# A change to a kernel

A Trainium2 kernel in Tile. Each change is traced through the code before it is run; then its result is given, and at the end why.

## The inputs

From the reference program:

~~~python
D_MODEL = 1024
BATCH = 1
SEQ = 1024
DEPTH = 1
GRID_W = 64
N_HEADS = 8
N_KV_HEADS = 2
HEAD_DIM = 64
ROPE_THETA = 10000.0
Q_BLOCK = 128
SSD_D_INNER = 1024
SSD_HEAD_DIM = 64
SSD_N_HEADS = SSD_D_INNER // SSD_HEAD_DIM
SSD_GROUPS = 2
SSD_HEADS_PER_GROUP = SSD_N_HEADS // SSD_GROUPS
SSD_D_STATE = 128
SSD_CONV_W = 5
SSD_CHUNK = 128
PEER_HEADS = 8
PEER_N_KEYS = 128
PEER_N_EXPERTS = PEER_N_KEYS * PEER_N_KEYS
PEER_D_QUERY = 256
PEER_D_HALF = PEER_D_QUERY // 2
PEER_TOPK = 16
PEER_TOKEN_BLOCK = 128
N_BRANCH = 2
EPS = 1e-6
ATT_Q_W = N_HEADS * HEAD_DIM
ATT_KV_W = N_KV_HEADS * HEAD_DIM
SSD_XBC_W = SSD_D_INNER + 2 * SSD_GROUPS * SSD_D_STATE
GATE_W = N_BRANCH * D_MODEL
IN_W = ATT_Q_W + 2 * ATT_KV_W + SSD_D_INNER + SSD_XBC_W + 2 * SSD_N_HEADS + GATE_W
kernel_name = 'hybrid_gqa_ssd_peer_encoder_block'
~~~

The reference program's inputs, by name, type and shape:

~~~text
x: float32 [1, 1024, 1024]
c: float32 [1, 1024]
ada_w: float32 [1, 1024, 6144]
ada_b: float32 [1, 6144]
norm1_w: float32 [1, 1024]
w_in: float32 [1, 1024, 5408]
q_gain: float32 [1, 64]
k_gain: float32 [1, 64]
conv_w: float32 [1, 5, 1536]
conv_b: float32 [1, 1536]
dt_bias_f: float32 [1, 16]
dt_bias_b: float32 [1, 16]
a_log_f: float32 [1, 16]
a_log_b: float32 [1, 16]
d_skip: float32 [1, 16]
ssd_norm_w: float32 [1, 1024]
w_attn_up: float32 [1, 512, 1024]
w_ssd_up: float32 [1, 1024, 1024]
w_out: float32 [1, 1024, 1024]
norm2_w: float32 [1, 1024]
peer_w_query: float32 [1, 1024, 2048]
peer_keys1: float32 [1, 8, 128, 128]
peer_keys2: float32 [1, 8, 128, 128]
peer_u: float32 [1, 16384, 1024]
peer_v: float32 [1, 16384, 1024]
final_norm_w: float32 [1024]
~~~

## The kernel

This version passes the check below. Parts that the changes do not touch are left out, as marked.

~~~python
from collections import deque
from contextlib import ExitStack
import numpy as np
import concourse.bass as bass
import concourse.tile as tile
from concourse import mybir
from concourse._compat import with_exitstack
F32 = mybir.dt.float32
FR = mybir.dt.float32r
BF = mybir.dt.bfloat16
I32 = mybir.dt.int32
U32 = mybir.dt.uint32
AF = mybir.ActivationFunctionType
OP = mybir.AluOpType
AX = mybir.AxisListType
PSUM = bass.MemoryType.PSUM
D = 1024
S = 1024
TB = 384
NT = S // 128
NB = -(-TB // 128)
TA = S - TB
TQ = NB * 128
CUTS = [(0, TQ), (TQ, (S - TQ) // 2), (TQ + (S - TQ) // 2, (S - TQ) // 2)]
EPS = 1e-6
NEG = -3.0e38
EG = 3
NPARK = 66
BSTEP = 3
FSTEP = 2
NROW = 6
NACC = 1
ROUTE = 2.0
QPOOL = 0
RSTEPS = 18
LEAD = 0.0
HRATE = 0.6
GTB = 1
PB = 7
NGA = 4
GB = 3
HOLD = 8
NAT = 8
GRATE = 0.4
RATE = 0.42
WR = 3
SB = 3
NSTG = 4
WH = 2
WL = 2
VB = 3
M0 = 2
TBLK = max(w for w in range(4, 65, 4) if TA % w == 0)
C_ADAB, C_N1, C_N2, C_FN, C_SN, C_CW, C_CB, C_DS, C_QG, C_KG = 0, 48, 56, 64, 72, 80, 140, 152, 160, 161
N_COLS = 162
K_ID, K_SEL, K_ONE, K_FOLD, N_KA = 0, 128, 640, 768, 832
K_BSEL, K_QSEL, N_KN, K_HSEL, K_U, K_L, K_GT, K_LT, N_KB = 0, 32, 544, 544, 1568, 1696, 1824, 1952, 2080
K_IO, K_I50, N_KR = 0, 128, 178
PARKED = [c for c in range(128) if (c + 1) * NPARK // 128 > c * NPARK // 128]
PAIRS = [(a, b) for a in range(16) for b in range(16) if (a + 1) * (b + 1) <= 16]
LENS = [16 // (a + 1) for a in range(16)]
STARTS = [sum(LENS[:a]) for a in range(16)]
NCAND = len(PAIRS)
def constants():
    p = np.arange(128)
    ka = np.zeros((128, N_KA), np.float32)
    ka[:, K_ID:K_ID + 128] = np.eye(128)
    for i in range(4):
        ka[32 * i, K_SEL + 128 * i:K_SEL + 128 * (i + 1)] = 1.0
    ka[:, K_ONE:K_ONE + 128] = 1.0
    ka[p, K_FOLD + p % 64] = 1.0
    kb = np.zeros((128, N_KB), np.float32)
    kb[p, K_BSEL + p // 64] = 1.0
    for j in range(8):
        for s in range(2):
            kb[2 * j + s, K_HSEL + 128 * j + 64 * s:K_HSEL + 128 * j + 64 * s + 64] = 1.0
    for i in range(4):
        for s in range(2):
            kb[32 * i + s, K_QSEL + 128 * i + 64 * s:K_QSEL + 128 * i + 64 * s + 64] = 1.0
    kb[:, K_U:K_U + 128] = p[:, None] <= p[None, :]
    kb[:, K_L:K_L + 128] = p[:, None] >= p[None, :]
    kb[:, K_GT:K_GT + 128] = p[:, None] > p[None, :]
    kb[:, K_LT:K_LT + 128] = p[:, None] < p[None, :]
    kr = np.zeros((128, N_KR), np.float32)
    kr[:, K_IO:K_IO + 128] = p[None, :]
    kr[:, K_I50:K_I50 + NCAND] = np.arange(NCAND)[None, :]
    return {"ka": ka, "kb": kb, "kr": kr}
def rope_tables():
    inv = (np.float32(10000.0) ** (-np.arange(0, 32, 2, dtype=np.float32) / np.float32(32))).astype(np.float32)
    t = np.arange(S)
    row, col = (t // 64).astype(np.float32), (t % 64).astype(np.float32)
    tab = np.zeros((2, 128, S), np.float32)
    for p in range(128):
        d = p % 64
        ang = (row if d < 32 else col) * inv[d % 16]
        tab[0, p] = np.cos(ang)
        tab[1, p] = np.sin(ang) * (-1.0 if d % 32 < 16 else 1.0)
    return tab
@with_exitstack
def block(ctx, tc, A, out, dbg=None):
    nc = tc.nc
    dbg = dbg or {}
    V, ACT, PE, POOL = nc.vector, nc.scalar, nc.tensor, nc.gpsimd
    def dump(name, i, ap):
        if name in dbg:
            nc.sync.dma_start(dbg[name][i], ap)
    def pool(name, side="left", space=None):
        kw = {"space": space} if space is not None else {"side": side}
        return tc.alloc_tile_pool(name=name, bufs=1, reuse_waits="tile", **kw)
    dram = ctx.enter_context(tc.tile_pool(name="dram", bufs=1, space=bass.MemoryType.DRAM))
    const = ctx.enter_context(tc.tile_pool(name="const", bufs=1))
    ka = const.tile([128, N_KA], F32, name="ka")
    nc.sync.dma_start(ka, A["ka"])
    cols = const.tile([128, N_COLS], F32, name="cols")
    nc.sync.dma_start(cols, A["cols"])
    rows = const.tile([128, 64], F32, name="rows")
    nc.sync.dma_start(rows, A["rows"].to_broadcast([128, 64]))
    mod = const.tile([128, 48], F32, name="mod")
    A1 = const.tile([128, 8], F32, name="A1")
    A2 = const.tile([128, 8], F32, name="A2")
    ident = ka[:, K_ID:K_ID + 128]
    one = ka[:, K_ONE:K_ONE + 128]
    def scratch(shape, name):
        return dram.tile(shape, F32, name=name)
    z_d = scratch([128, 8, S], "z_d")
    g_d = scratch([16, 128, S], "g_d")
    xs_d = scratch([128, 12, S], "xs_d")
    sb_d = scratch([7, 128, D], "sb_d")
    y_d = scratch([128, 8, S], "y_d")
    att_d = scratch([128, 4, S], "att_d")
    x1_d = scratch([128, 8, S], "x1_d")
    a_d = scratch([NPARK, 128, TA], "a_d")
    G_d = scratch([128, TA // TBLK, 128, TBLK], "G_d")
    def manual(*engines):
        m = tc.manual_schedule(engines={getattr(mybir.EngineType, e) for e in engines})
        m.__enter__()
        return lambda: m.__exit__(None, None, None)
    def f32(t):
        return t.bitcast(F32)
    def v2(ap):
        return ap.rearrange("p (s w) -> p s w", s=2)
    def split(src, hi, lo, eng=None):
        ACT.copy(hi, src)
        (eng or POOL).tensor_tensor(lo, src, f32(hi), op=OP.subtract)
    wp = pool("wp")
    def weights(src, kd, eng=None):
        hi = wp.tile([128, 8, 128], FR, name="wh", bufs=WH)
        lo = wp.tile([128, 8, 128], FR, name="wl", bufs=WL)
        for k in range(0, kd, 4):
            raw = wp.tile([128, 4, 128], F32, name="wr", bufs=WR)
            nc.sync.dma_start(raw, src[:, k:k + 4])
            split(raw, hi[:, k:k + 4], lo[:, k:k + 4], eng)
        return hi, lo
    def mm3(o, w, x, first, last):
        (wh, wl), (xh, xl) = w, x
        PE.matmul(o, lhsT=wh, rhs=xh, start=first, stop=False)
        PE.matmul(o, lhsT=wh, rhs=xl, start=False, stop=False)
        PE.matmul(o, lhsT=wl, rhs=xh, start=False, stop=last)
    def sums(sq, acc, n, first, last, sel=None):
        q = n // 4
        for i in range(4):
            PE.matmul(acc[32 * i:32 * i + 32, :q], lhsT=one[:, 0:32] if sel is None else sel,
                      rhs=sq[:, i * q:(i + 1) * q], start=first, stop=last)
    def rstd(p, acc, n, scale, bufs=1):
        q = n // 4
        t, r, w = (p.tile([128, q], F32, name=f"rstd{i}_{q}", bufs=bufs) for i in range(3))
        V.tensor_scalar(t, acc[:, :q], scale, EPS, op0=OP.mult, op1=OP.add)
        ACT.activation(r, t, AF.Sqrt)
        V.reciprocal(r, r)
        for _ in range(2):
            V.tensor_tensor(w, r, r, op=OP.mult)
            V.scalar_tensor_tensor(w, w, -0.5, t, op0=OP.mult, op1=OP.mult)
            V.scalar_tensor_tensor(r, w, 1.5, r, op0=OP.add, op1=OP.mult)
        return r
    def rbcast(o, rs, n, sel=None):
        q = n // 4
        w = n if n <= 512 else n // 2
        for i in range(4):
            s, at = divmod(i * q, w)
            dst = o[:, s, at:at + q] if n > 512 else o[:, at:at + q]
            PE.matmul(dst, lhsT=(ka[:, K_SEL + 128 * i:K_SEL + 128 * (i + 1)] if sel is None else sel[:, 128 * i:128 * (i + 1)]),
                      rhs=rs, start=True, stop=True, skip_group_check=True)
        return o if n > 512 else o[:, :n]
    psA = pool("psA", space=PSUM)
    def P2():
        return psA.tile([128, 2, 512], F32, name="pa", bufs=3)
    def P1():
        return psA.tile([128, 512], F32, name="pb", bufs=2)
    hp = pool("hp", "right")
    hh = hp.tile([128, 8, S], FR, name="hh")
    hl = hp.tile([128, 8, S], FR, name="hl")
    p0 = pool("p0")
    def ada(i0, i1, new, cs):
        for i in range(i0, i1):
            at = new()
            nc.sync.dma_start(at, A["adaT"][i])
            V.scalar_tensor_tensor(at, at, 1.0, cs, op0=OP.mult, op1=OP.mult, accum_out=mod[:, i:i + 1])
        V.tensor_add(mod[:, i0:i1], mod[:, i0:i1], cols[:, C_ADAB + i0:C_ADAB + i1])
    def condition(cs):
        nc.sync.dma_start(cs, A["cv"].to_broadcast([128, D]))
        ACT.activation(cs, cs, AF.Silu)
        return cs
    def at_tile():
        return p0.tile([128, D], F32, name="at", bufs=NAT)
    done = manual("DVE", "Pool", "Activation")
    cs = condition(p0.tile([128, D], F32, name="cs"))
    def shift_scale(m):
        ada(m, m + 1, at_tile, cs)
        ada(8 + m, 9 + m, at_tile, cs)
        V.scalar_tensor_tensor(A1[:, m:m + 1], mod[:, 8 + m:9 + m], 1.0, cols[:, C_N1 + m:C_N1 + m + 1], op0=OP.add, op1=OP.mult)
    for m in range(2):
        shift_scale(m)
    xt = p0.tile([128, 8, S], F32, name="xt")
    for m in range(8):
        nc.sync.dma_start(xt[:, m], A["xT"][:, m])
    FIRST = (4, 0, 1)
    acc = P1()
    for m in range(8):
        sq = p0.tile([128, S], F32, name="sq", bufs=2)
        ACT.activation(sq, xt[:, m], AF.Square)
        sums(sq, acc, S, m == 0, m == 7)
    raws = [p0.tile([128, 8, 128], F32, name="w3r", bufs=2) for _ in range(2)]
    for m, raw in zip(FIRST[1:], raws):
        nc.sync.dma_start(raw, A["wi"][m])
    r = rstd(p0, acc, S, 1.0 / D)
    W3 = [weights(A["wi"][FIRST[0]], 8)]
    for raw in raws:
        W3.append([p0.tile([128, 8, 128], FR, name=n, bufs=2) for n in ("w3h", "w3l")])
        split(raw, *W3[-1])
    rb = p0.tile([128, S], F32, name="rb")
    ACT.copy(v2(rb), rbcast(P2(), r, S))
    O3 = [P2() for _ in FIRST]
    for m in range(8):
        (POOL if m > 1 else V).tensor_tensor(xt[:, m], xt[:, m], rb, op=OP.mult)
    for m in range(8):
        t = xt[:, m]
        ACT.activation(t, t, AF.Identity, bias=mod[:, m:m + 1], scale=A1[:, m:m + 1])
        split(t, hh[:, m], hl[:, m], V)
        for (wh, wl), o in zip(W3, O3):
            for j in range(2):
                js = slice(j * 512, (j + 1) * 512)
# ... lines 242 to 246 left out
    def w_in(m, dest):
        wh, wl = weights(A["wi"][m], 8)
        for j in range(2):
            o = dest(j)
            for kd in range(8):
                js = slice(j * 512, (j + 1) * 512)
                mm3(o, (wh[:, kd], wl[:, kd]), (hh[:, kd, js], hl[:, kd, js]), kd == 0, kd == 7)
            yield j, o
    pq = pool("pq", "right")
    qs = [pq.tile([128, S], FR, name=f"qs{h}") for h in range(8)]
    kh = [pq.tile([128, S], FR, name=f"kh{h}") for h in range(2)]
    kl = [pq.tile([128, S], FR, name=f"kl{h}") for h in range(2)]
    vs = pq.tile([128, 8, 2, 2, 64], FR, name="vs")
    pr = pool("pr")
    kb = pr.tile([128, N_KN], F32, name="kb")
    nc.sync.dma_start(kb, A["kb"][:, :N_KN])
    cos = pr.tile([128, S], F32, name="cos")
    sin = pr.tile([128, S], F32, name="sin")
    nc.sync.dma_start(cos, A["rope"][0])
    nc.sync.dma_start(sin, A["rope"][1])
    def raw_tile(m):
        raw = pr.tile([128, S], F32, name="raw", bufs=5)
        o = P2()
        for j, oj in w_in(m, lambda j: o[:, j]):
            ACT.copy(raw[:, j * 512:(j + 1) * 512], oj)
        return raw
    def norms(m, raw):
        sq = pr.tile([128, S], F32, name="sq")
        ACT.activation(sq, raw, AF.Square)
        acc = P1()
        sums(sq, acc, S, True, True, kb[:, K_BSEL:K_BSEL + 32])
        return m, raw, rstd(pr, acc, S, 1.0 / 64, 3)
    def values_of(raw):
        o = P2()
        for b in range(8):
            PE.transpose(o[:, b // 4, (b % 4) * 128:(b % 4 + 1) * 128], raw[:, b * 128:(b + 1) * 128], ident)
        ov = o.rearrange("p s (b k d) -> p (s b) k d", b=4, k=2)
        ACT.copy(vs[:, :, :, 0, :], ov)
        V.tensor_tensor(vs[:, :, :, 1, :], ov, f32(vs)[:, :, :, 0, :], op=OP.subtract)
    def heads(m, raw, r):
        rb = rbcast(P2(), r, S, kb[:, K_QSEL:K_QSEL + 512])
        g = cols[:, C_KG:C_KG + 1] if m == 4 else cols[:, C_QG:C_QG + 1]
        V.scalar_tensor_tensor(v2(raw), v2(raw), g, rb, op0=OP.mult, op1=OP.mult)
        sw = pr.tile([128, S], F32, name="sw")
# ... lines 291 to 296 left out
        if m < 4:
# ... lines 298 to 301 left out
            V.tensor_tensor(f[0:64], b, f32(f)[64:128], op=OP.subtract)
        else:
            for g, src in ((0, a), (1, b)):
                own = f32(kh[g])[g * 64:g * 64 + 64]
# ... lines 306 to 310 left out
    for m, o in zip(FIRST, O3):
        raw = pr.tile([128, S], F32, name="raw", bufs=5)
# ... lines 313 to 331 left out
    dr = drp.tile([32, S], F32, name="dr")
    pc = pool("pc")
    half = pc.tile([128, 12], F32, name="half")
    V.tensor_scalar(half, cols[:, C_CB:C_CB + 12], 0.5, None, op0=OP.mult)
    def conv_tiles():
        for m in (8, 9, 10, 11, 12, 0, 1, 2, 3, 4, 5, 6, 7):
            if m == 12:
                for j, o in w_in(18, lambda j: psB.tile([128, 512], F32, name="w", bufs=1)):
# ... lines 340 to 342 left out
            pad = pc.tile([128, S + 4], F32, name="pad")
            POOL.memset(pad[:, 0:2], 0.0)
            POOL.memset(pad[:, S + 2:S + 4], 0.0)
            for j, o in w_in(6 + m, lambda j: psB.tile([128, 512], F32, name="w", bufs=1)):
                ACT.copy(pad[:, 2 + j * 512:2 + (j + 1) * 512], o)
            cv = pc.tile([128, S], F32, name="cv", bufs=2)
            for k in range(5):
                w = cols[:, C_CW + 5 * m + k:C_CW + 5 * m + k + 1]
                if k == 0:
                    V.tensor_scalar(cv, pad[:, 0:S], w, None, op0=OP.mult)
                else:
                    V.scalar_tensor_tensor(cv, pad[:, k:k + S], w, cv, op0=OP.mult, op1=OP.add)
            th = pc.tile([128, S], F32, name="th")
# ... lines 356 to 360 left out
    def probabilities(g, qb):
        for r in range(4):
            h = 4 * g + r
            o = psB.tile([128, 2, 512], F32, name="s", bufs=2)
# ... lines 365 to 368 left out
            st = pt.tile([128, 4], F32, name="st", bufs=6)
            V.tensor_reduce(st[:, 0:1], o, axis=AX.XY, op=OP.max)
            V.tensor_scalar(st[:, 1:2], st[:, 0:1], -0.125, None, op0=OP.mult)
            p = pt.tile([128, S], F32, name="p", bufs=PB)
# ... lines 373 to 376 left out
    def values(g, qb, P):
        oo = psB.tile([128, 512], F32, name="oo")
        for sb in range(8):
            tp = psB.tile([128, 512], F32, name="tp", bufs=2)
            for r in range(4):
                PE.transpose(tp[:, r * 128:(r + 1) * 128], P[r][:, sb * 128:(sb + 1) * 128], ident)
            th = pt.tile([128, 512], FR, name="th", bufs=2)
            tl = pt.tile([128, 512], FR, name="tl", bufs=2)
            split(tp, th, tl, V)
            w = vs[:, sb, g].rearrange("p a d -> p (a d)")
            PE.matmul(oo, lhsT=w, rhs=th, start=(sb == 0), stop=False)
            PE.matmul(oo, lhsT=w, rhs=tl, start=False, stop=(sb == 7))
            yield
        low = pt.tile([64, 512], F32, name="low")
        ACT.copy(low, oo[64:128, :])
        at = pt.tile([128, 2, 128], F32, name="at")
# ... lines 393 to 396 left out
    def gate_tiles():
        for m in range(24 - NGA, 24):
            t = pc.tile([128, S], F32, name="cv", bufs=2)
            for j, o in w_in(19 + m, lambda j: psB.tile([128, 512], F32, name="w", bufs=1)):
                ACT.copy(t[:, j * 512:(j + 1) * 512], o)
            nc.sync.dma_start(g_d[m - 8], t)
            yield
    def columns():
        yield from conv_tiles()
        yield from gate_tiles()
    conv = columns()
    vals = iter(())
    for g in range(2):
        for qb in range(8):
            P = []
# ... lines 412 to 429 left out
    def C2():
        return psC.tile([128, 2, 512], F32, name="pa", bufs=2)
    def C1():
        return psC.tile([128, 512], F32, name="pb", bufs=3)
    kbp = pool("kbp")
    kb = kbp.tile([128, N_KB], F32, name="kb")
# ... lines 436 to 438 left out
    mr = kbp.tile([128, 2, 128], FR, name="mr")
    dtp = pool("dtp")
    av = dtp.tile([128, 8, 32], F32, name="av")
    avh = dtp.tile([128, 8, 32], FR, name="avh")
    avl = dtp.tile([128, 8, 32], FR, name="avl")
    dt = dtp.tile([128, 8, 32], F32, name="dt")
    dd = dtp.tile([128, 8, 32], F32, name="dd")
    tot = dtp.tile([128, 8, 32], F32, name="tot")
    ysum = dtp.tile([128, S // 4], F32, name="ysum")
    ss = pool("ss")
    la1 = []
    def W1():
        return psC.tile([128, 512], F32, name="w", bufs=1)
    part1 = []
    def fill():
        for m in range(24 - NGA):
            for j, o in w_in(19 + m, lambda j: W1()):
                t = ss.tile([128, 512], F32, name="zg", bufs=2)
                js = slice(j * 512, (j + 1) * 512)
                if m < 8:
                    ACT.activation(t, o, AF.Silu)
                    nc.sync.dma_start(z_d[:, m, js], t)
                else:
                    ACT.copy(t, o)
                    nc.sync.dma_start(g_d[m - 8, :, js], t)
# ... lines 464 to 466 left out
        am = p.tile([128, 8, S], FR, name="am")
        la1.append(p)
        la1.append(part1)
        for m in range(4):
            for j in range(2):
                js = slice(j * 512, (j + 1) * 512)
                t = p.tile([128, 512], F32, name="gt", bufs=3)
                nc.sync.dma_start(t, att_d[:, m, js])
                split(t, am[:, m, js], am[:, 4 + m, js])
        for m in range(8):
            wh, wl = weights(A["wau"][m], 4)
            part1.append(p.tile([128, S], F32, name="mh", bufs=8))
            for j in range(2):
                js = slice(j * 512, (j + 1) * 512)
                gt = p.tile([128, 512], F32, name="gt", bufs=3)
# ... lines 482 to 489 left out
    def step(k):
        for _ in range(k):
            next(filler, None)
    def discretize():
# ... lines 494 to 497 left out
        w5 = wd.tile([128, 5, 8, 32], F32, name="w5")
# ... lines 499 to 513 left out
        ea = wd.tile([128, 32], F32, name="ea")
        ACT.activation(ea, rows[:, 32:64], AF.Exp)
        V.scalar_tensor_tensor(av, dt, -1.0, ea.unsqueeze(1).to_broadcast([128, 8, 32]), op0=OP.mult, op1=OP.mult)
        split(av, avh, avl)
        dump("dt", slice(None), dt)
        wd.release()
# ... lines 520 to 532 left out
    def tokens(c):
        cl = slice(c * 128, (c + 1) * 128)
        xc = ss.tile([128, 12, 128], F32, name="xc", bufs=2)
        nc.sync.dma_start(xc, xs_d[:, :, cl])
        o = C2()
        for m in range(8):
            PE.transpose(o[:, m // 4, (m % 4) * 128:(m % 4 + 1) * 128], xc[:, m], ident)
        xk = ss.tile([128, D], F32, name="xk")
        ACT.copy(v2(xk), o)
        return xc, xk
    def states(c, d, xc, xk):
# ... lines 544 to 546 left out
        bk = ss.tile([128, 256], F32, name="bk")
        ACT.copy(bk, o[:, :256])
        xd = ss.tile([128, D], F32, name="xd")
# ... lines 550 to 555 left out
    def advance(src, o, c, d):
        dst = ss.tile([128, D], F32, name="St", bufs=2)
        if src is None:
            ACT.copy(v2(dst), o)
            return dst
        t = ss.tile([128, D], F32, name="adv")
        V.tensor_tensor(t.rearrange("p (h d) -> p h d", h=16), src.rearrange("p (h d) -> p h d", h=16),
                        tot[:, c, 16 * d:16 * d + 16].unsqueeze(2).to_broadcast([128, 16, 64]), op=OP.mult)
        V.tensor_tensor(v2(dst), o, v2(t), op=OP.add)
        return dst
    def outputs(c, xc, xk, Sf):
# ... lines 567 to 571 left out
        cb = ss.tile([128, 2, 2, 128], F32, name="cb")
        V.tensor_tensor(cb[:, 0], ov, mU.unsqueeze(1).to_broadcast([128, 2, 128]), op=OP.mult)
        V.tensor_tensor(cb[:, 1], ov, mL.unsqueeze(1).to_broadcast([128, 2, 128]), op=OP.mult)
        o = C1()
        for d, msk in ((0, mU), (1, mL)):
            PE.matmul(o[0:16, d * 128:(d + 1) * 128], lhsT=av[:, c, 16 * d:16 * d + 16], rhs=msk, start=True, stop=True,
                      skip_group_check=True)
        dec = ss.tile([16, 2, 128], F32, name="dec")
        ACT.activation(dec, o[0:16, :256].rearrange("p (d l) -> p d l", d=2), AF.Exp)
        Sb = None
        if c < 7:
            Sb = ss.tile([128, D], F32, name="Sb")
            nc.sync.dma_start(Sb, sb_d[c])
        dirs = [d for d in range(2) if (Sf, Sb)[d] is not None]
        ds = slice(dirs[0], dirs[-1] + 1)
        for g in range(2):
            R = []
            for d, msk in ((0, mU), (1, mL)):
                for nm, src in (("h", avh), ("l", avl)):
                    r = ss.tile([128, 8, 128], FR, name=f"r{d}{nm}")
                    a = f32(src)[:, c, 16 * d + 8 * g:16 * d + 8 * g + 8]
                    POOL.tensor_tensor(r, msk.unsqueeze(1).to_broadcast([128, 8, 128]),
                                       a.unsqueeze(2).to_broadcast([128, 8, 128]), op=OP.mult)
                    R.append((mr[:, d], r))
            o = C2()
            for j in range(2):
                for i, (w, r) in enumerate(R):
                    PE.matmul(o[:, j], lhsT=w, rhs=r[:, 4 * j:4 * j + 4], start=(i == 0), stop=(i == 3))
            E = ss.tile([128, 8, 128], F32, name="E")
            ACT.activation(E.rearrange("p (s h) l -> p s (h l)", s=2), o, AF.Exp)
            M = ss.tile([128, 8, 128], F32, name="M", bufs=2)
            POOL.tensor_tensor(M, cb[:, 1, g:g + 1].to_broadcast([128, 8, 128]),
                               dt[:, c, 16 + 8 * g:24 + 8 * g].unsqueeze(2).to_broadcast([128, 8, 128]), op=OP.mult)
            for r in range(8):
                V.scalar_tensor_tensor(M[:, r], cb[:, 0, g], dt[:, c, 8 * g + r:8 * g + r + 1], M[:, r],
                                       op0=OP.mult, op1=OP.add)
            V.tensor_tensor(M, M, E, op=OP.mult)
            y = C1()
            for r in range(8):
                h = 8 * g + r
                PE.matmul(y[64 * (r % 2):64 * (r % 2) + 64, (r // 2) * 128:(r // 2 + 1) * 128],
                          lhsT=xk[:, h * 64:(h + 1) * 64], rhs=M[:, r], start=True, stop=True, skip_group_check=True)
            od = C2()
            for d in dirs:
                for j in range(4):
                    PE.matmul(od[:, d, j * 128:(j + 1) * 128],
                              lhsT=kb[0:16, K_HSEL + 128 * (4 * g + j):K_HSEL + 128 * (4 * g + j + 1)],
                              rhs=dec[:, d], start=True, stop=True, skip_group_check=True)
            de = ss.tile([128, 2, 512], F32, name="de", bufs=2)
            ACT.copy(de[:, ds], od[:, ds])
            of = C2()
            for d in dirs:
                st = (Sf, Sb)[d]
                for j in range(4):
                    hs = slice((8 * g + 2 * j) * 64, (8 * g + 2 * j + 2) * 64)
                    PE.matmul(of[:, d, j * 128:(j + 1) * 128], lhsT=st[:, hs], rhs=xc[:, 10 + g],
                              start=True, stop=True, skip_group_check=True)
            V.tensor_tensor(de[:, ds], of[:, ds], de[:, ds], op=OP.mult)
            yt = ss.tile([128, 4, 128], F32, name="yt", bufs=2)
            ytf = yt.rearrange("p a l -> p (a l)")
            V.tensor_tensor(ytf, y, de[:, dirs[0]], op=OP.add)
            if len(dirs) == 2:
                V.tensor_tensor(ytf, ytf, de[:, 1], op=OP.add)
            for j in range(4):
                m = 4 * g + j
                V.scalar_tensor_tensor(yt[:, j], xc[:, m], cols[:, C_DS + m:C_DS + m + 1], yt[:, j], op0=OP.mult, op1=OP.add)
            zt = ss.tile([128, 4, 128], F32, name="zt")
            nc.sync.dma_start(zt, z_d[:, 4 * g:4 * g + 4, cl_(c)])
            V.tensor_tensor(yt, yt, zt, op=OP.mult)
            nc.sync.dma_start(y_d[:, 4 * g:4 * g + 4, cl_(c)], yt)
            ACT.activation(zt, yt, AF.Square)
            if g == 0:
                oq = C1()
                qr = slice(32 * (c // 2), 32 * (c // 2) + 32)
            for j in range(4):
                PE.matmul(oq[qr, :128], lhsT=one[:, 0:32], rhs=zt[:, j], start=(g == 0 and j == 0),
                          stop=(g == 1 and j == 3))
            step(FSTEP)
        ACT.copy(ysum[qr, (c % 2) * 128:(c % 2) * 128 + 128], oq[qr, :128])
    def cl_(c):
        return slice(c * 128, (c + 1) * 128)
    discretize()
    Sb = None
    for c in range(7, 0, -1):
        xc, xk = tokens(c)
        Sb = advance(Sb, states(c, 1, xc, xk), c, 1)
        nc.sync.dma_start(sb_d[c - 1], Sb)
        step(BSTEP)
    Sf = None
    for c in range(8):
        xc, xk = tokens(c)
        outputs(c, xc, xk, Sf)
        if c < 7:
            Sf = advance(Sf, states(c, 0, xc, xk), c, 0)
    step(10 ** 6)
    ss.release()
    psC.release()
    psD = pool("psD", space=PSUM)
    def P2():
        return psD.tile([128, 2, 512], F32, name="pa", bufs=2)
    def P1():
        return psD.tile([128, 512], F32, name="pb", bufs=4)
    def flat(ap):
        return ap.rearrange("p s w -> p (s w)")
    rb = flat(rbcast(P2(), rstd(dtp, ysum, S, 1.0 / D), S))
    dtp.release()
    kbp.release()
    drp.release()
    la1, part1 = la1
    bp = pool("bp")
    h2t = bp.tile([128, NB, D], F32, name="h2t")
    bidx = bp.tile([128, NB, 128], I32, name="bidx")
    bg = bp.tile([128, NB, 128], F32, name="bg")
    hx = pool("hx")
    la = pool("la")
    lt = pool("lt")
    def halves(nm, dt):
        return [(la.tile([128, TQ], dt, name="b" + nm, bufs=8), hx.tile([128, TA], dt, name="a" + nm, bufs=8))
                for _ in range(8)]
    def part(x, m, t0, n):
        return x[m][0][:, t0:t0 + n] if t0 < TQ else x[m][1][:, t0 - TB:t0 - TB + n]
    def long(name, bufs=2):
        return lt.tile([128, S], F32, name=name, bufs=bufs)
    def spread(t, hi, lo, m):
        for t0, n in ((0, TQ), (TQ, S - TQ)):
            split(t[:, t0:t0 + n], part(hi, m, t0, n), part(lo, m, t0, n))
    def product(w, xh, xl, consume):
        wh, wl = w
        for t0, n in CUTS:
            o = P1()[:, :n]
            for kd in range(8):
                mm3(o, (wh[:, kd], wl[:, kd]), (part(xh, kd, t0, n), part(xl, kd, t0, n)), kd == 0, kd == 7)
            consume(t0, n, o)
    yy = halves("h", F32)
    for m in range(8):
        for t0, n in ((0, TQ), (TQ, S - TQ)):
            nc.sync.dma_start(part(yy, m, t0, n), y_d[:, m, t0:t0 + n])
    yh, yl = halves("h", FR), halves("l", FR)
    for m in range(8):
        t = long("t")
        for t0, n in ((0, TQ), (TQ, S - TQ)):
            V.scalar_tensor_tensor(t[:, t0:t0 + n], part(yy, m, t0, n), cols[:, C_SN + m:C_SN + m + 1], rb[:, t0:t0 + n],
                                   op0=OP.mult, op1=OP.mult)
        spread(t, yh, yl, m)
        dump("ssd", m, t)
    ada(16, 48, lambda: long("sq"), condition(long("t")))
    V.scalar_tensor_tensor(A2, mod[:, 32:40], 1.0, cols[:, C_N2:C_N2 + 8], op0=OP.add, op1=OP.mult)
    dump("mod", slice(None), mod)
    ml = la1.tile([128, 8, S], FR, name="am")
    mh = []
    for m in range(8):
        gt = long("gt")
        nc.sync.dma_start(gt, g_d[8 + m])
        ACT.activation(gt, gt, AF.Sigmoid)
        def gate(t0, n, o):
            V.tensor_tensor(gt[:, t0:t0 + n], o, gt[:, t0:t0 + n], op=OP.mult)
        product(weights(A["wsu"][m], 8), yh, yl, gate)
        V.tensor_tensor(gt, gt, part1[m], op=OP.add)
        mh.append(la1.tile([128, S], FR, name="mh", bufs=8))
        split(gt, mh[m], ml[:, m])
        dump("merged", m, gt)
    x1 = halves("h", F32)
    def mixed_out(cuts):
        lo, hi = cuts[0][0], sum(cuts[-1])
        acc = P1()
        for m in range(8):
            xt = long("gt")
            nc.sync.dma_start(xt[:, lo:hi], A["xT"][:, m, lo:hi])
            wh, wl = weights(A["wo"][m], 8)
            sq = long("sq")
            for t0, n in cuts:
                o = P1()[:, :n]
                for kd in range(8):
                    mm3(o, (wh[:, kd], wl[:, kd]), (mh[kd][:, t0:t0 + n], ml[:, kd, t0:t0 + n]), kd == 0, kd == 7)
                V.scalar_tensor_tensor(part(x1, m, t0, n), o, mod[:, 16 + m:17 + m], xt[:, t0:t0 + n],
                                       op0=OP.mult, op1=OP.add)
            nc.sync.dma_start(x1_d[:, m, lo:hi], part(x1, m, lo, hi - lo))
            ACT.activation(sq[:, lo:hi], part(x1, m, lo, hi - lo), AF.Square)
            sums(sq[:, lo:hi], acc, hi - lo, m == 0, m == 7)
        return acc
    def normed(cuts, acc):
        lo, hi = cuts[0][0], sum(cuts[-1])
        n = hi - lo
        rb = rbcast(P1() if n <= 512 else P2(), rstd(lt, acc, n, 1.0 / D), n)
        rbs = [rb] if n <= 512 else [rb[:, j, :n // 2] for j in range(2)]
        for m in range(8):
            t = long("t")
            for (t0, n), rb in zip(cuts, rbs):
                V.scalar_tensor_tensor(t[:, t0:t0 + n], part(x1, m, t0, n), A2[:, m:m + 1], rb, op0=OP.mult, op1=OP.mult)
            h = t[:, lo:hi]
            ACT.activation(h, h, AF.Identity, bias=mod[:, 24 + m:25 + m], scale=1.0)
            split(h, part(xh, m, lo, hi - lo), part(xl, m, lo, hi - lo))
            if lo == 0:
                if TB < TQ:
                    split(t[:, TB:TQ], xh[m][1][:, :TQ - TB], xl[m][1][:, :TQ - TB])
                o = P1()
                for b in range(NB):
                    PE.transpose(o[:, b * 128:b * 128 + 128], t[:, b * 128:b * 128 + 128], ident)
                ACT.copy(h2t[:, :, m * 128:m * 128 + 128], o[:, :NB * 128].rearrange("p (b c) -> p b c", b=NB))
            dump("h2", (m, slice(None), slice(lo, hi)), h)
    accs = [mixed_out(CUTS[:1]), mixed_out(CUTS[1:])]
    la1.release()
    rt = pool("rt", "right")
    kr = rt.tile([128, N_KR], F32, name="kr")
    nc.sync.dma_start(kr, A["kr"])
    iota = kr[:, K_IO:K_IO + 128]
    xh, xl = halves("h", FR), halves("l", FR)
    normed(CUTS[:1], accs[0])
    normed(CUTS[1:], accs[1])
    lt.release()
    h2h, h2l = ([x[m][1] for m in range(8)] for x in (xh, xl))
    rd = pool("rd", "right")
    best = [rd.tile([128, 4, 2, 8, 16], F32, name="best", bufs=2) for _ in range(2)]
    where = [rd.tile([128, 4, 2, 8, 16], U32, name="where", bufs=2) for _ in range(2)]
    sp = pool("sp", "right")
    keys = sp.tile([128, 16, 128], F32, name="keys")
    nc.sync.dma_start(keys, A["keys"])
    def query(w, q, cuts):
        wh, wl = w
        for t0, n in cuts:
            o = P1()[:, :n]
            for kd in range(8):
                mm3(o, (wh[:, kd], wl[:, kd]), (part(xh, kd, t0, n), part(xl, kd, t0, n)), kd == 0, kd == 7)
            ACT.copy(q[:, t0:t0 + n], o)
            yield n * 24 * 4.2e-4
    def score(m, q, blks):
        n = len(blks)
        s = sp.tile([128, n, 128], F32, name="s", bufs=SB)
        o = P2().rearrange("p s (b k) -> p (s b) k", b=4)
        for i, b in enumerate(blks):
            PE.matmul(o[:, i], lhsT=q[:, b * 128:(b + 1) * 128], rhs=keys[:, m], start=True, stop=True, skip_group_check=True)
        ACT.copy(s, o[:, :n])
        return s
    def top(m, s, b):
        h, x = divmod(m, 2)
        t = sp.tile([128, 128], F32, name="st", bufs=2)
        v, w = best[b // 4][:, b % 4, x, h], where[b // 4][:, b % 4, x, h]
        V.max(v[:, 0:8], s)
        V.match_replace(t, v[:, 0:8], s, NEG)
        V.max(v[:, 8:16], t)
        V.max_index(w[:, 0:8], v[:, 0:8], s)
        V.max_index(w[:, 8:16], v[:, 8:16], t)
    def new_q():
        return sp.tile([128, S], F32, name="q", bufs=2)
    for m in range(16):
        q = new_q()
        for _ in query(weights(A["wq"][m], 8), q, CUTS[:1]):
            pass
        s = score(m, q, range(NB))
        for b in range(NB):
            top(m, s[:, b], b)
    def held(blk):
        return min(128, TB - blk * 128)
    routed = {}
    def route(blk):
        def T(shape, name, dt=F32, bufs=1):
            return rd.tile(shape, dt, name=name, bufs=bufs)
        v = best[blk // 4][:, blk % 4]
        fi = T([128, 2, 8, 16], "rf")
        V.tensor_copy(fi, where[blk // 4][:, blk % 4])
        V.tensor_scalar(fi[:, 0], fi[:, 0], 128.0, None, op0=OP.mult)
        cand = T([128, 8, NCAND], "rc")
        cidx = T([128, 8, NCAND], "rx")
        for a in list(range(5)) + [5, 8]:
            na = {5: 3, 8: 8}.get(a, 1)
            nb = LENS[a]
            s0 = STARTS[a]
            for src, dst in ((v, cand), (fi, cidx)):
                if nb > 1:
                    V.tensor_tensor(dst[:, :, s0:s0 + na * nb].rearrange("p h (a b) -> p h a b", a=na),
                                    src[:, 0, :, a:a + na].unsqueeze(3).to_broadcast([128, 8, na, nb]),
                                    src[:, 1, :, 0:nb].unsqueeze(2).to_broadcast([128, 8, na, nb]), op=OP.add)
                else:
                    V.tensor_tensor(dst[:, :, s0:s0 + na], src[:, 0, :, a:a + na],
                                    src[:, 1, :, 0:1].to_broadcast([128, 8, na]), op=OP.add)
        yield
        sc = T([128, 8, 16], "rs")
        pos = T([128, 8, 16], "rp", U32)
        for h in range(8):
            tmp = T([128, NCAND], "ru", bufs=2)
            a, b, c = sc[:, h, 0:8], sc[:, h, 8:16], cand[:, h]
            V.max(a, c)
            V.match_replace(tmp, a, c, NEG)
            V.max(b, tmp)
            V.max_index(pos[:, h, 0:8], a, c)
            V.max_index(pos[:, h, 8:16], b, tmp)
            if h % 4 == 3:
                yield
        pf = T([128, 8, 16], "rq")
        V.tensor_copy(pf, pos)
        ex = T([128, 8, 16], "re")
        g = T([128, 8, 16], "rg")
        V.tensor_tensor(g, sc, sc[:, :, 0:1].to_broadcast([128, 8, 16]), op=OP.subtract)
        ACT.activation(g, g, AF.Exp)
        oh = {}
        def picked(h):
            V.tensor_reduce(ex[:, h], oh.pop(h), axis=AX.X, op=OP.add)
        for h in range(8):
            oh[h] = T([128, 16, NCAND], "ro", bufs=2)
            V.tensor_tensor(oh[h], kr[:, K_I50:K_I50 + NCAND].unsqueeze(1).to_broadcast([128, 16, NCAND]),
                            pf[:, h].unsqueeze(2).to_broadcast([128, 16, NCAND]), op=OP.is_equal)
            POOL.tensor_tensor(oh[h], oh[h], cidx[:, h:h + 1].to_broadcast([128, 16, NCAND]), op=OP.mult)
            yield
            if h:
                picked(h - 1)
        picked(7)
        exf = ex.rearrange("p h k -> p (h k)")
        sm = T([128, 8, 2], "rm")
        V.tensor_reduce(sm[:, :, 0:1], g, axis=AX.X, op=OP.add)
        V.reciprocal(sm[:, :, 1:2], sm[:, :, 0:1])
        V.tensor_tensor(g, g, sm[:, :, 1:2].to_broadcast([128, 8, 16]), op=OP.mult)
        gf = g.rearrange("p h k -> p (h k)")
        dump("ex", blk, exf)
        dump("gw", blk, gf)
        if blk < NB:
            n = held(blk)
            V.tensor_copy(bidx[:n, blk], exf[:n])
            V.tensor_copy(bg[:n, blk], gf[:n])
            if n == 128:
                yield
                return
        ei = T([128, 3, 128], "ri3", I32)
        V.tensor_copy(ei[:, 0], exf)
        V.tensor_scalar(ei[:, 1], ei[:, 0], 7, None, op0=OP.logical_shift_right)
        V.tensor_scalar(ei[:, 2], ei[:, 0], 127, None, op0=OP.bitwise_and)
        ef = T([128, 3, 128], "rif", bufs=2)
        V.tensor_copy(ef[:, 0:2], ei[:, 1:3])
        V.tensor_copy(ef[:, 2], gf)
        routed[blk] = ef
        yield
    def across(ef):
        o = P1()
        for i in range(3):
            PE.transpose(o[:, i * 128:(i + 1) * 128], ef[:, i], ident)
        ig = rd.tile([128, 3, 128], F32, name="rig", bufs=2)
        ACT.copy(ig.rearrange("p a b -> p (a b)"), o[:, :384])
        return ig
    def final(p, src, t0, n, x1):
        tl = slice(t0, t0 + n)
        nc.sync.dma_start(x1, x1_d[:, :, tl])
        acc = P1()
        for m in range(8):
            V.scalar_tensor_tensor(x1[:, m], src[:, m], mod[:, 40 + m:41 + m], x1[:, m], op0=OP.mult, op1=OP.add)
            sq = p.tile([128, n], F32, name="fsq", bufs=2)
            ACT.activation(sq, x1[:, m], AF.Square)
            sums(sq, acc, n, m == 0, m == 7)
        yield
# ... lines 919 to 921 left out
        for m in range(8):
            V.scalar_tensor_tensor(x1[:, m], x1[:, m], cols[:, C_FN + m:C_FN + m + 1], rb, op0=OP.mult, op1=OP.mult)
        nc.sync.dma_start(out[:, :, tl], x1)
    def fetched():
        A_, acc, ahead = {}, {}, []
        def use(b, tab, s, r):
# ... lines 928 to 936 left out
            if s == 0:
                acc[b] = rt.tile([128, D], F32, name="bacc", bufs=NACC)
                V.tensor_scalar(acc[b][:n], r, A_[b][:n, 0:1], None, op0=OP.mult)
            else:
                V.scalar_tensor_tensor(acc[b][:n], r, A_[b][:n, s:s + 1], acc[b][:n], op0=OP.mult, op1=OP.add)
            if s == 127:
                yield from finish(b)
        def finish(b):
            n = held(b)
            o = P2().rearrange("p s (m t) -> p (s m) t", m=4)[:, :, :n]
            for m in range(8):
                PE.transpose(o[:, m], acc[b][:n, m * 128:(m + 1) * 128], ident[:n, :n])
            x1 = rt.tile([128, 8, 128], F32, name="bacc", bufs=NACC)
            yield
            yield from final(rt, o, b * 128, n, x1[:, :, :n])
        for b in range(NB):
            A_[b] = rt.tile([128, 128], F32, name="ba", bufs=2)
            n = held(b)
            for tab in "uv":
                for s in range(128):
                    r = rt.tile([128, D], F32, name="br", bufs=NROW)
# ... lines 958 to 967 left out
    def pump(k):
        nonlocal credit
        credit += k
        while credit >= 1:
            credit -= 1
            next(fetch, None)
    W2 = TA // 2
    la.release()
    dn = pool("dn")
    def va(ap):
        return ap.rearrange("p (s w) -> p s w", s=2)
# ... lines 979 to 982 left out
    def load():
        src = next(sources, None)
        if src is not None:
            loaded.append(weights(src, 8))
    load()
    load()
    def hidden_parts(c):
# ... lines 990 to 997 left out
        a = dn.tile([128, TA], F32, name="a", bufs=2)
# ... lines 999 to 1001 left out
    def parking():
        for i, c in enumerate(PARKED):
            for a in hidden_parts(c):
                if a is not None:
                    nc.sync.dma_start(a_d[i], a)
                yield
    park = parking()
    def quad(ig, t):
        x = gp.tile([128, 2, 4, 128], F32, name="quad", bufs=GB)
        V.tensor_tensor(x, iota.unsqueeze(1).unsqueeze(1).to_broadcast([128, 2, 4, 128]),
                        ig[:, 0:2, t:t + 4].unsqueeze(3).to_broadcast([128, 2, 4, 128]), op=OP.is_equal)
        if t // 4 % 4 < QPOOL:
            POOL.tensor_tensor(x[:, 1], x[:, 1], ig[:, 2, t:t + 4].unsqueeze(2).to_broadcast([128, 4, 128]), op=OP.mult)
        else:
            for j in range(4):
                ACT.activation(x[:, 1, j], x[:, 1, j], AF.Identity, scale=ig[:, 2, t + j:t + j + 1])
        return x
    def place(stg, q, x):
        o = P1()
        ov = o.rearrange("p (i t) -> p i t", t=4)
        for j in range(4):
            PE.matmul(ov[:, :, j], lhsT=x[:, 1, j], rhs=x[:, 0, j], start=True, stop=True, skip_group_check=True)
        w = 128 // NSTG
        for k in range(NSTG):
            ACT.copy(stg[k][:, :, q * 4:q * 4 + 4], ov[:, w * k:w * k + w])
# ... lines 1027 to 1029 left out
    def gathers(us):
        nonlocal at_dve, owed
        owed += us * GRATE * early
        while owed >= 1:
            owed -= 1
            at_dve += 1.2
            next(fetch, None)
    def run(job, us):
        nonlocal at_dve
        next(job, None)
        at_dve += us
        gathers(us)
    def hide(us, lead=0.0):
        nonlocal at_pe, at_dve, parks
        at_pe += us
        while at_pe < at_dve + lead and parks < 4 * NPARK - HOLD:
            parks += 1
            at_pe += part_us
            next(park, None)
    def route_first():
        nonlocal early
        for blk in range(NB):
            for _ in route(blk):
                yield
            early = 1
# ... lines 1055 to 1058 left out
    def follow(us):
        nonlocal at_pe
        at_pe += us
        while at_dve < at_pe:
            if tops:
                top(*tops.popleft())
                run(iter(()), 1.05)
            if at_dve < at_pe:
                run(rout, ROUTE)
    q0 = None
    for m in range(17):
        if m < 16:
            q = new_q()
            for us in query(loaded.popleft(), q, CUTS[1:]):
                follow(us)
            load()
# ... lines 1075 to 1092 left out
    def placed():
        nonlocal stg
        t, x = made.pop(0)
        if t % TBLK == 0:
            stg = [gp.tile([128, 128 // NSTG, TBLK], F32, name="stg", bufs=NSTG + 1) for _ in range(NSTG)]
        place(stg, t % TBLK // 4, x)
        if (t + 4) % TBLK == 0:
            w = 128 // NSTG
            for u in range(NSTG):
                nc.sync.dma_start(G_d[:, t // TBLK, w * u:w * u + w], stg[u])
    b0 = TB // 128
    if b0 == NB:
        for _ in route(b0):
# ... lines 1106 to 1109 left out
    for blk in range(b0, NT):
        ahead = route(blk + 1) if blk + 1 < NT else iter(())
        steps = over = 0
        first = max(0, TB - blk * 128)
        for k in range((128 - first) // 4):
            while steps < (k + 1) * RSTEPS / ((128 - first) // 4 - 6):
                steps += 1
                if next(ahead, ahead) is not ahead:
                    run(iter(()), ROUTE)
                    hide(0.0)
                else:
                    over += 1
                    if over == 4 and blk + 1 < NT:
                        crossed[blk + 1] = across(routed.pop(blk + 1))
            t = first + 4 * k
            made.append((blk * 128 + t - TB, quad(crossed[blk], t)))
            run(iter(()), 1.14)
            if len(made) == GB:
# ... lines 1128 to 1139 left out
    acc = d2.tile([128, 8, TA], F32, name="acc")
    groups = [range(i, min(i + EG, 128)) for i in range(0, 128, EG)]
    W = {}
    def turns(grp):
        full = [k for k in range(len(grp)) if grp[k] not in PARKED]
        return full[:1] + [k for k in range(len(grp)) if grp[k] in PARKED] + full[1:]
    jobs = []
    def tick(us):
        if jobs:
            jobs.pop(0)()
        pump(us * RATE)
    def hidden(c):
        for a in hidden_parts(c):
            tick(1.93)
        return a
    def parked(c):
        a = dn.tile([128, TA], F32, name="a", bufs=2)
        nc.sync.dma_start(a, a_d[PARKED.index(c)])
        return a
    def weigh(c, a, gt):
        av_ = a.rearrange("p (b t) -> p b t", t=TBLK)
        V.tensor_tensor(av_, av_, gt, op=OP.mult)
        wh = d2.tile([128, TA], FR, name="Wh", bufs=EG + 1)
        wl = d2.tile([128, TA], FR, name="Wl", bufs=EG + 1)
        split(a, wh, wl, V)
        W[c] = (wh, wl)
    T = {}
    def vtab(c, u):
        raw = d2.tile([128, 4, 128], F32, name="vr", bufs=VB)
        nc.sync.dma_start(raw, A["v"][128 * c:128 * (c + 1), 512 * u:512 * u + 512].rearrange("p (a b) -> p a b", a=4))
        hi = d2.tile([128, 4, 128], FR, name=f"vh{u}", bufs=EG)
        lo = d2.tile([128, 4, 128], FR, name=f"vl{u}", bufs=EG)
        split(raw, hi, lo)
        T[c, u] = (hi, lo)
    def mixed(grp, halves=((0, 1),), during={}, after=None):
        seq = [grp[i] for i in turns(grp)]
        for hv, m in [(hv, m) for hv in halves for m in range(8)]:
            for j in hv:
# ... lines 1178 to 1185 left out
                elif grp is groups[0]:
                    ACT.copy(acc[:, m, js], o[:, :W2])
                else:
                    V.tensor_tensor(acc[:, m, js], acc[:, m, js], o[:, :W2], op=OP.add)
            if m in during:
# ... lines 1191 to 1193 left out
    def places(grp):
        gt = d2.tile([128, TA // TBLK, EG, TBLK], F32, name="gt", bufs=GTB)
        nc.sync.dma_start(gt[:, :, :len(grp)], G_d[:, :, grp[0]:grp[-1] + 1])
        return gt
# ... lines 1198 to 1203 left out
    for gi, grp in enumerate(groups):
# ... lines 1205 to 1207 left out
        c0 = grp[todo[0]]
        a0 = parked(c0) if c0 in PARKED else hidden(c0)
        def w0():
            weigh(c0, a0, gt[:, :, todo[0]])
        if gi == 0:
            w0()
        else:
            during = {M0: w0}
            for k, c in enumerate(grp):
# ... lines 1217 to 1219 left out
        for k in todo[1:]:
            c = grp[k]
            if c in PARKED:
                weigh(c, parked(c), gt[:, :, k])
                tick(0)
            else:
                weigh(c, hidden(c), gt[:, :, k])
    while jobs:
# ... lines 1228 to 1230 left out
    for m in range(8):
        x1 = rt.tile([128, TA], F32, name="br", bufs=NROW)
        nc.sync.dma_start(x1, x1_d[:, m, TB:])
        V.scalar_tensor_tensor(acc[:, m], acc[:, m], mod[:, 40 + m:41 + m], x1, op0=OP.mult, op1=OP.add)
    total = [P2()[:, 0], None]
    def last(m, j, js, o):
        x = acc[:, m, js]
        V.scalar_tensor_tensor(x, o, mod[:, 40 + m:41 + m], x, op0=OP.mult, op1=OP.add)
        sq = rt.tile([128, W2], F32, name="br", bufs=NROW)
# ... lines 1240 to 1243 left out
        if m == 7:
            rb = rbcast(P2()[:, 0], rstd(rt, total[j], W2, 1.0 / D), W2)
            for k in range(8):
                x = acc[:, k, js]
                V.scalar_tensor_tensor(x, x, cols[:, C_FN + k:C_FN + k + 1], rb, op0=OP.mult, op1=OP.mult)
                if k % 2:
                    nc.sync.dma_start(out[:, k - 1:k + 1, TB + j * W2:TB + (j + 1) * W2], acc[:, k - 1:k + 1, js])
    mixed(groups[-1], ((0,), (1,)), after=last)
    dump("acc", slice(None), acc)
# ... lines 1253 to 1259 left out
_INS = ["xT", "cv", "adaT", "wi", "wau", "wsu", "wo", "wq", "keys", "u", "uT", "v", "cols", "rows", "ka", "kb", "kr", "rope"]
def lay_out(x, c, ada_w, ada_b, norm1_w, w_in, q_gain, k_gain, conv_w, conv_b, dt_bias_f, dt_bias_b, a_log_f, a_log_b,
            d_skip, ssd_norm_w, w_attn_up, w_ssd_up, w_out, norm2_w, peer_w_query, peer_keys1, peer_keys2, peer_u, peer_v,
            final_norm_w):
    def tiles(w):
        k, n = w.shape
        return w.reshape(k // 128, 128, n // 128, 128).transpose(2, 1, 0, 3).reshape(n // 128, 128, k)
    def col(a):
        return a.reshape(-1, 128).T
# ... lines 1269 to 1271 left out
    cols = np.concatenate([
        col(ada_b[0]), col(norm1_w[0]), col(norm2_w[0]), col(final_norm_w), col(ssd_norm_w[0]),
        conv_w[0].T.reshape(12, 128, 5).transpose(1, 0, 2).reshape(128, 60), col(conv_b[0]),
        col(np.repeat(d_skip[0], 64)), col(np.tile(q_gain[0], 2)), col(np.tile(k_gain[0], 2))], axis=1)
# ... lines 1276 to 1284 left out
_SHAPES = {"wi": (43, 128, 8, 128), "wsu": (8, 128, 8, 128), "wo": (8, 128, 8, 128), "wq": (16, 128, 8, 128)}
def build(nc, arrays, out, dbg=None):
    A = {}
    for n in _INS:
        a = arrays[n]
        A[n] = nc.dram_tensor(n, a.shape, mybir.dt.from_np(a.dtype), kind="ExternalInput").ap()
    with tile.TileContext(nc) as tc:
        block(tc, A, out, dbg)
def prepare(inputs):
    arr = lay_out(**{n: np.asarray(a) for n, a in inputs.items()})
    return {n: np.ascontiguousarray(a.reshape(_SHAPES.get(n, a.shape))) for n, a in arr.items()}
def kernel(**inputs):
    import concourse.bacc as bacc
    from concourse.bass_utils import run_bass_kernel_spmd
    arrays = prepare(inputs)
    nc = bacc.Bacc("TRN2", target_bir_lowering=False, num_devices=1)
    out = nc.dram_tensor("out", (128, 8, S), F32, kind="ExternalOutput").ap()
    build(nc, arrays, out)
    r = run_bass_kernel_spmd(nc, [arrays], core_ids=[0])
    o = r.results[0]["out"]
    return np.ascontiguousarray(o.transpose(2, 1, 0).reshape(1, S, D))
~~~

## The check

Each version is built for the chip and then run in the instruction-level simulator with its race detector on. The run must end, and the outputs must be finite and agree with the reference within bounds. A version can fail by a data race, a semaphore race, a deadlock, NaN or inf, wrong values, a read of memory that it has not written, or a refusal by the build. The simulator fills memory that was never written with NaN and refuses most reads of bytes that still belong to an earlier tile. Tile gives a tile its slot at its first write; tiles of one tag take their slots in the order in which the code first writes them, while other ready work may be reordered; a deadlock over slots is found when the kernel is built.

## Change 1, to the kernel above

~~~diff
--- before.py
+++ after.py
@@ -16,7 +16,7 @@
 PSUM = bass.MemoryType.PSUM
 D = 1024
 S = 1024
-TB = 384
+TB = 352
 NT = S // 128
 NB = -(-TB // 128)
 TA = S - TB
~~~

### Trace

1. The one hunk changes `TB` from 384 to 352.
- Derived values: `NB = -(-352 // 128)` = 3, `TQ` = 384 and `CUTS` = (0,384), (384,320), (704,320) all stay as they were.
- `TA` goes from 640 to 672 and `W2` from 320 to 336. `TBLK` goes from 64 to 56, since 60 and 64 do not divide 672. `held(2)` becomes 96 and `b0` becomes 2.
- It touches `a_d`, `G_d`, the `hx` tags "ah" and "al", `a`, `acc`, `Wh`, `Wl`, `gt`, `stg`, `rstd`, the branch `if TB < TQ`, `route`, `finish` and `final`.

2. Does `part` stay in bounds? `x[m][1][:, t0 - TB:t0 - TB + n]` gives 32:352 for (384,320), 352:672 for (704,320) and 32:672 for (384,640). All fit in width 672. For `yy`, `yh`, `yl` and `x1`, columns 0:32 are unwritten, but every printed read goes through `part` and starts at 32.

3. Who writes columns 0:32 of `h2h` and `h2l`? `split(t[:, TB:TQ], xh[m][1][:, :TQ - TB], xl[m][1][:, :TQ - TB])` does, in the first `normed` call. Its source `t[:, 352:384]` lies inside `h = t[:, 0:384]`, which has been normed and shifted by then. The second call fills 32:672, so the values are complete.

4. That write moves the first write of `xh[m][1]`, so which slot does it need? Tag "ah" has `bufs=8` and carries `yy`, `yh`, `x1`, `xh` in turn.
- `xh = halves("h", FR)` is made while all eight `x1[m][1]` tiles, written in `mixed_out(CUTS[1:])`, hold the eight slots.
- `x1[m][1]` is last read in `normed(CUTS[1:], accs[1])` by `V.scalar_tensor_tensor(t[:, t0:t0 + n], part(x1, m, t0, n), A2...)`.
- With `TB = 384` the first write of `xh[m][1]` followed that read in the same trip m, so one slot was freed and one taken.
- With 352, trip 0 of the first call needs a ninth "ah" slot. It must wait for some `x1[k][1]` to be released, which happens only in the second call.
- Tag "al" is clear, because `yl` has no reader after the `wsu` products.

5. Can the second call run ahead to free that slot? Its read of `x1[0][1]` writes a new `t = long("t")`, with `bufs=2`. Tiles of one tag are first written in code order. Number the first call's tiles t0 to t7 and the second call's t8 to t15.
- Trip 0: t0 takes slot A. `ACT.copy(hi, src)` into `xh[0][1][:, :32]` reads t0 and waits for an "ah" slot, so A stays held.
- Trip 1: t1 takes slot B. Its copy into `xh[1][1]` waits the same way, so B stays held.
- Trip 2: t2 needs A or B, and neither is released. t3 to t7 queue behind it.
- t8 is the first tile whose write reads `x1[0][1]`, and it comes after t7.
The cycle closes: t0's release needs an "ah" slot, that slot needs t8 written, t8 needs t2, and t2 needs t0 or t1 released. Reordering other work cannot break it, since the second call holds the only remaining readers of `x1[m][1]`. This is a deadlock over slots, found at build.

6. Could a trace-time refusal come first through shapes?
- `rstd` for `W2` has q = 84. For `final` with n = 96 it has q = 24. Both get their own tags through `f"rstd{i}_{q}"`.
- Each matmul output of 336 fp32 is 1344 bytes and fits a 2 KiB bank.
- `finish` transposes `acc[b][:96, ...]` with `ident[:96, :96]` into 96 of 128 columns, starting at partition 0.
- `stg` is [128, 32, 56], and `t % TBLK // 4` runs 0 to 13, the last covering columns 52:56.
These operands are legal.

7. The placing loop: block 2 has `first` = 96, eight quads and divisor 8 − 6 = 2. Offsets run 0 to 28, block 3 starts at 32, and the last quad starts at 668 and ends at 672 = 12 × 56. `route(2)` with n = 96 skips the `return` and sets `routed[2]`. The lines that build `crossed[2]` when `b0 != NB`, and parts of `hidden_parts`, `mixed`, `use` and `last`, are left out and are not judged.

8. Space: `hx` grows by 16 × 128 = 2048 bytes a partition, `acc` by 1024, and `Wh` plus `Wl` by 1024. `gt` goes from 7680 to 8064 bytes and `stg` shrinks. The total cannot be formed from the printed lines.

9. The cycle of step 5 holds on every schedule and is met when the kernel is built, before any simulated value. A space refusal from step 8 is only possible and ranks below it. The forecast is a deadlock between tags "ah" and "t" in `normed`.

Verdict before the run: it deadlocks (chance of passing: 7 in 100).

### Result

The version deadlocked.

~~~text
DeadlockException: Deadlock detected!
Tile t_9884 (needed by I-9885, InstTensorScalarPtr from kernel.py::760) is waiting for a slot of tag 't' (without tag= or offset=, a tile's tag is its name) of pool 'lt' (bufs=2); all of that tag's slots are held by t_9860, t_9872.
Tile ah_9812 (needed by I-9865, InstTensorCopy from kernel.py::143) is waiting for a slot of tag 'ah' (without tag= or offset=, a tile's tag is its name) of pool 'hx' (bufs=8); all of that tag's slots are held by ah_8860, ah_8862, ah_8864, ah_8866, ah_8868, ah_8870, ah_8872, ah_8874.
Tile wr_10224 (needed by I-10225, InstDMACopy from kernel.py::151) is waiting for a slot of tag 'wr' (without tag= or offset=, a tile's tag is its name) of pool 'wp' (bufs=3); all of that tag's slots are held by wr_10159, wr_10163, wr_10220.
Tile wh_10157 (needed by I-10161, InstTensorCopy from kernel.py::143) is waiting for a slot of tag 'wh' (without tag= or offset=, a tile's tag is its name) of pool 'wp' (bufs=2); all of that tag's slots are held by wh_10035, wh_10096.
If the tiles on a line above must be live at the same time, raise bufs= for their tag or give some of them another tag.
  line 1302, in kernel: build(nc, arrays, out)
  line 1291, in build: with tile.TileContext(nc) as tc:
~~~

## Trying a fix

Step 5 found this fault. t_9860 and t_9872 hold both `t` slots while t_9884 waits. I-9865, the copy in `split`, wants ah_9812, but ah_8860 to ah_8874, the eight `x1[m][1]` tiles, hold all `ah` slots until the second `normed` call. The first write of `xh[m][1]` must move there.

~~~diff
--- before.py
+++ after.py
@@ -762,7 +762,8 @@
             ACT.activation(h, h, AF.Identity, bias=mod[:, 24 + m:25 + m], scale=1.0)
             split(h, part(xh, m, lo, hi - lo), part(xl, m, lo, hi - lo))
+            if lo > 0 and TB < TQ:
+                for pair in (xh[m], xl[m]):
+                    ACT.copy(pair[1][:, :TQ - TB], f32(pair[0])[:, TB:TQ])
             if lo == 0:
-                if TB < TQ:
-                    split(t[:, TB:TQ], xh[m][1][:, :TQ - TB], xl[m][1][:, :TQ - TB])
                 o = P1()
                 for b in range(NB):
~~~

Each `xh[m][1]` is now first written after the last read of `x1[m][1]` in the same trip, so an `ah` slot is free. The 32 columns come from `xh[m][0]` and `xl[m][0]`, which already hold the rounded halves and stay live for `query`. No tile is added. The remaining risk is what the deadlock hid: the left-out lines for block 2. Passing is more likely than not. Chance of passing: 69 in 100.

The patched version passed the check.

The pass confirms that moving the first write of `xh[m][1]` into the second `normed` call cures the fault, and `TB = 352` is kept; the patched version was not run on a chip. Columns 0:32 of `xh[m][1]` and `xl[m][1]` now become ready only in that second call, so an earlier fill is given up. The printed code shows no second place to mend. The check passed the left-out lines without testing any alone.

## Why change 1 failed

The check's rule decides the case: tiles of one tag are first written in the order in which the code writes them, so the `t` tiles of the second `normed` call cannot come before those of the first. Before the change `TB` equalled `TQ`, the branch `if TB < TQ` was dead, and each `xh[m][1]` was first written after `x1[m][1]` was last read in the same trip.

On a chip. The build stops while the instructions are being ordered, so no program exists and nothing reaches a chip.

The trace in hindsight. The forecast was right. Steps 4 and 5 decided it, and both hold. The space doubt of step 8 is settled for this check by the patched version, which keeps `TB = 352` and was not refused. Its pass also bears out the outputs at 352 within the check's bounds, including what step 7 left unjudged in the left-out lines.

To carry over. When a change moves a tile's first write earlier, as a constant that switches on a dormant branch can, count the live tiles of its tag against `bufs` at that point. Then check whether the read that frees a slot sits behind another tag that the waiting instruction keeps full.
